# A change to a kernel

A Trainium2 kernel in Tile for eight cores. Each change is traced through the code before it is run; then its result is given, and at the end why.

## The inputs

From the reference program:

~~~python
D_MODEL = 1024
BATCH = 1
SEQ = 1024
DEPTH = 1
RET_HEADS = 4
RET_DK = 128
RET_DV = 256
RET_CHUNK = 128
GLA_HEADS = 4
GLA_DK = 128
GLA_DV = 256
GLA_RANK = 16
GLA_TAU = 16.0
GLA_LOG_GATE_MIN = -1.0
GLA_CHUNK = 64
SWA_Q_HEADS = 16
SWA_KV_HEADS = 4
SWA_HEAD_DIM = 64
SWA_WINDOW = 128
N_BRANCH = 3
BRANCH_WIDTH = RET_HEADS * RET_DV
D_FF = -(-8 * D_MODEL // (3 * 256)) * 256
NORM_EPS = 1e-6
GN_EPS = 1e-5
IN_SPLITS = (
    RET_HEADS * RET_DK, RET_HEADS * RET_DK, RET_HEADS * RET_DV, RET_HEADS * RET_DV,
    GLA_HEADS * GLA_DK, GLA_HEADS * GLA_DK, GLA_HEADS * GLA_DV, GLA_HEADS * GLA_DV, GLA_RANK,
    SWA_Q_HEADS * SWA_HEAD_DIM, SWA_KV_HEADS * SWA_HEAD_DIM, SWA_KV_HEADS * SWA_HEAD_DIM,
    N_BRANCH * D_MODEL,
)
D_IN = sum(IN_SPLITS)
kernel_name = "hybrid_retnet_gla_swa_gated_block"
_drawn_inputs = setup_float32
def setup_float32(seed: int = 0) -> dict:
    key = jax.random.key(0)
    ks = jax.random.split(key, 17)
    f32 = jnp.float32
    def nrm(k, shape, scale):
        return jax.random.normal(k, shape, f32) * scale
    def gain(k, n):
        return 1.0 + nrm(k, (DEPTH, n), 0.05)
    return {
        'x': nrm(ks[0], (BATCH, SEQ, D_MODEL), 1.0),
        'norm_mix_pre': gain(ks[1], D_MODEL),
        'norm_mix_post': gain(ks[2], D_MODEL),
        'w_in': nrm(ks[3], (DEPTH, D_MODEL, D_IN), D_MODEL ** -0.5),
        'ret_norm_w': gain(ks[4], RET_HEADS * RET_DV),
        'ret_norm_b': nrm(ks[5], (DEPTH, RET_HEADS * RET_DV), 0.02),
        'gla_w_alpha2': nrm(ks[6], (DEPTH, GLA_RANK, GLA_HEADS * GLA_DK), GLA_RANK ** -0.5),
        'gla_b_alpha': nrm(ks[7], (DEPTH, GLA_HEADS * GLA_DK), 0.1),
        'gla_norm_w': gain(ks[8], GLA_HEADS * GLA_DV),
        'attn_sinks': nrm(ks[9], (DEPTH, SWA_Q_HEADS), 0.5),
        'w_branch': nrm(ks[10], (DEPTH, N_BRANCH, BRANCH_WIDTH, D_MODEL), BRANCH_WIDTH ** -0.5),
        'w_out': nrm(ks[11], (DEPTH, D_MODEL, D_MODEL), D_MODEL ** -0.5),
        'norm_ffn_pre': gain(ks[12], D_MODEL),
        'norm_ffn_post': gain(ks[13], D_MODEL),
        'ffn_w_gate': nrm(ks[14], (DEPTH, D_MODEL, D_FF), D_MODEL ** -0.5),
        'ffn_w_up': nrm(ks[15], (DEPTH, D_MODEL, D_FF), D_MODEL ** -0.5),
        'ffn_w_down': nrm(ks[16], (DEPTH, D_FF, D_MODEL), D_FF ** -0.5),
    }
def setup_float32(seed=0):
    import zlib
    import numpy as np
    out = dict(_drawn_inputs(seed))
    spreads = {}
    factors = {'ret_norm_b': 4.897, 'attn_sinks': 3.247}
    for name, (base, spread) in spreads.items():
        noise = np.random.default_rng([zlib.crc32(name.encode()), seed]).standard_normal(out[name].shape)
        drawn = base * np.exp(spread * noise) if base else spread * noise
        out[name] = __import__('jax').numpy.asarray(drawn.astype(out[name].dtype))
    for name, factor in factors.items():
        out[name] = (out[name] * factor).astype(out[name].dtype)
    return out
def setup_inputs():
    return {k: jnp.asarray(v).astype(jnp.bfloat16) for k, v in setup_float32(0).items()}
~~~

## The kernel

This version passes the check below. Parts that the changes do not touch are left out, as marked.

~~~python
import math
import concourse.bass as bass
from concourse import mybir
from concourse.replica_groups import get_cc_xor_peer_info
F32 = mybir.dt.float32
BF16 = mybir.dt.bfloat16
I32 = mybir.dt.int32
U8 = mybir.dt.int8
ACT = mybir.ActivationFunctionType
ALU = mybir.AluOpType
AX = mybir.AxisListType
S = 1024
D = 1024
NT = 8
KD = 8
DFF = 2816
NF = DFF // 128
NEG = -1.0e30
GROUP = [list(range(8))]
C_GQ, C_GA, C_SQ, C_SK, C_GATE = 3072, 6144, 6160, 7184, 7696
KB = 1024
Z1 = 87 * KB
Z2 = 127 * KB
ZT = 177 * KB
TOP = 208 * KB - 160
OFF = {}
def _lay(start, items):
    for name, kb in items:
        OFF[name] = int(start)
        start += kb * KB
    return int(start)
# ... lines 32 to 56 left out
_lay(OFF["y"], [("gaT", 2), ("alpha2", 0.25), ("ga_own", 0.25)])
_e = _lay(Z1, [(f"w{a}{i}", 8 if i < 5 else 4) for i in range(6) for a in "gu"])
assert _e <= ZT
_lay(OFF["wg0"], [("every0", 3.5), ("every1", 3.5), ("every2", 3.5), ("every3", 3.5)])
# ... lines 61 to 65 left out
def input_shard_spec():
    head = ("core_b", "hbm")
    return {
        "x": (None, ("core_a", "core_b", "hbm"), None),
        "ret_norm_w": (None, head),
        "ret_norm_b": (None, head),
        "gla_norm_w": (None, head),
        "gla_w_alpha2": (None, None, head),
        "gla_b_alpha": (None, head),
        "attn_sinks": (None, ("core_a", "core_b", "hbm")),
    }
def kernel(tc, ins, outs):
    nc = tc.nc
    out = outs[0]
    ET = mybir.EngineType
    pid_sp = nc.sync.partition_id()
    pid_dve = nc.vector.partition_id()
    pid_act = nc.scalar.partition_id()
    x = ins["x"][0]
    w_in = ins["w_in"][0].rearrange("(k p) c -> p k c", p=128)
# ... lines 86 to 88 left out
    ):
        small = [SMALL0]
        seen = {}
        def kt(shape, dt, name, bufs=1):
            free = math.prod(shape[1:]) * mybir.dt.size(dt)
            off = OFF.get(name, seen.get(name))
            if off is None:
                off = seen[name] = small[0]
                small[0] += -(-free // 32) * 32 * bufs
                assert small[0] <= SMALL1, (name, small[0])
            return keep.tile(shape, dt, name=name, tag=name, bufs=bufs, offset=off)
        def bank(shape, dt=F32, name="mm", tag="mm", bufs=8):
            return psp.tile(shape, dt, name=name, tag=tag, bufs=bufs)
# ... lines 102 to 118 left out
        def h_tile(k, t):
            return hT[k // 2][:, t, k % 2, :]
        def h_half(k, half):
            return hT[k // 2][:, half * 4 : half * 4 + 4, k % 2, :]
        gaT = kt([32, NT, 128], BF16, "gaT")
        kv_all = kt([128, 8, 512], BF16, "kv_all")
        with (
            tc.manual_schedule(engines={ET.PE, ET.Activation, ET.DVE, ET.Pool, ET.SP}),
            tc.collective(
                replica_groups=GROUP,
                shared_outs=[rcvg[:], rcvs[:], rcvl[:], gaT[:], kv_all[:]] + [piece[:] for piece in hT],
                sems=9,
            ) as cc,
        ):
            xcut = ((0, 640), (640, D))
            xo = [kt([128, hi - lo], BF16, f"xo{h}") for h, (lo, hi) in enumerate(xcut)]
            for h, (lo, hi) in enumerate(xcut):
                nc.scalar.dma_start(out=xo[h][:], in_=x[:, lo:hi])
            def feature_tile(k):
                h = k * 128 // xcut[0][1]
                return xo[h][:, k * 128 - xcut[h][0] : (k + 1) * 128 - xcut[h][0]]
            wpre = kt([KD, 128], BF16, "wpre")
            nc.sync.dma_start(
                out=wpre[:], in_=ins["norm_mix_pre"][0].rearrange("(k p) -> k p", p=128)
            )
            wskv = kt([128, KD, 64], BF16, "wskv")
            wga = kt([128, KD, 32], BF16, "wga")
            nc.gpsimd.memset(wga[:], 0.0)
            kv_off = C_SK + (pid_sp % 2) * 256 + (pid_sp // 2) * 64
            nc.sync.dma_start(out=wskv[:], in_=w_in[:, :, bass.ds(kv_off, 64)])
            nc.sync.dma_start(out=wga[:, :, 0:16], in_=w_in[:, :, C_GA : C_GA + 16])
            wsq = kt([128, KD, 128], BF16, "wsq")
            nc.sync.dma_start(out=wsq[:], in_=w_in[:, :, bass.ds(C_SQ + pid_sp * 128, 128)])
            alpha2 = kt([32, 128], BF16, "alpha2")
            nc.gpsimd.memset(alpha2[:], 0.0)
            nc.sync.dma_start(out=alpha2[0:16, :], in_=ins["gla_w_alpha2"][0])
            balpha = kt([128, 1], BF16, "balpha")
            nc.sync.dma_start(out=balpha[:], in_=ins["gla_b_alpha"].rearrange("o p -> p o"))
            sink = kt([128, 2], BF16, "sink")
            nc.sync.dma_start(out=sink[:], in_=ins["attn_sinks"][0:1, :].to_broadcast([128, 2]))
            base_v = (pid_sp // 4) * 3072 + 1024 + (pid_sp % 4) * 256
            wvg = kt([128, KD, 2, 256], BF16, "wvg")
            def load_vg(k):
                for a in range(2):
                    ld = nc.sync.dma_start(
                        out=wvg[:, k : k + 2, a, :],
                        in_=w_in[:, k : k + 2, bass.ds(base_v + 1024 * a, 256)],
                    )
                    first = ld if a == 0 else first
                return first
            load_vg(0)
            def after(ins, sent):
                tc.add_manual_dep(
                    ins.ins, sent.name,
                    mybir.DependencyInfo(
                        mybir.DependencyClass.Sync, mybir.DependencyReason.DATA
                    ),
                    reason="bulk loads behind the messages",
                )
            ones_f = kt([128, 128], BF16, "setup")
            nc.gpsimd.memset(ones_f[:], 1.0)
            nc.gpsimd.memset(mhalf[:], -0.5)
            nc.gpsimd.affine_select(
                out=ident[:], in_=ones_f[:], pattern=[[-1, 128]],
                compare_op=ALU.is_equal, fill=0.0, base=0, channel_multiplier=1,
            )
            scratch = kt([128, 1], F32, "scratch")
            nc.scalar.activation(scratch[:], ident[:, 0:1], ACT.Sqrt)
            smask = kt([128, NT, 128], BF16, "smask")
            nc.vector.memset(smask[:], 1.0)
            nc.vector.memset(smask[:, :, 0:1], 0.0)
            sv = kt([128, NT, 64], BF16, "sv")
            tab = kt([128, 7, 8], F32, "tab")
            nc.gpsimd.memset(tab[:], 0.0)
            nc.gpsimd.memset(tab[:, 0, 0:4], 1.0)
            nc.gpsimd.memset(tab[:, 1, 4:8], 1.0)
            nc.gpsimd.memset(tab[:, 3, 0:4], 1e-5)
            nc.gpsimd.memset(tab[:, 6, 0:4], 1e30)
            nc.gpsimd.memset(tab[:, 3, 4:8], 1e-6)
            rx = kt([128, 8], F32, "ssx")
            jk = kt([128, xcut[0][1]], BF16, "junka")
            nc.scalar.activation(jk[:], xo[0][:], ACT.Square, accum_out=rx[:, 0:1])
            jk = kt([128, D - xcut[0][1]], BF16, "junkv")
            nc.vector.scalar_tensor_tensor(
                out=jk[:], in0=xo[1][:], scalar=1.0, in1=xo[1][:], op0=ALU.mult, op1=ALU.mult,
                accum_out=rx[:, 1:2],
            )
            nc.gpsimd.tensor_scalar(rx[:, 2:3], rx[:, 0:1], 1.0 / D, 1e-6, ALU.mult, ALU.add)
            nc.scalar.activation(
                rx[:, 3:4], rx[:, 1:2], ACT.Sqrt, scale=1.0 / D, bias=rx[:, 2:3]
            )
            warm = bank([128, 512])
            for _ in range(4):
                nc.tensor.matmul(warm[:], lhsT=ident[:], rhs=smask[:, 0:4, :], start=True, stop=True)
            wpre_f = kt([128, KD], F32, "wpre_f")
            wps = bank([128, KD], BF16)
            nc.tensor.transpose(wps[:], wpre[:], ident[0:KD, 0:KD])
            diag = kt([128, 128], BF16, "diag")
            nc.vector.reciprocal(rx[:, 4:5], rx[:, 3:4])
            nc.vector.tensor_scalar_mul(diag[:], ident[:], rx[:, 4:5])
            nc.scalar.copy(wpre_f[:], wps[:])
            incx, hos = [], []
            for i in range(4):
                ho = kt([128, 2, 128], BF16, f"ho{i}")
                for j in range(2):
                    k = 2 * i + j
                    tp = bank([128, 128])
                    nc.tensor.matmul(
                        tp[:], lhsT=feature_tile(k), rhs=diag[:], start=True, stop=True
                    )
                    if j == 0:
                        nc.vector.tensor_scalar_mul(ho[:, j, :], tp[:], wpre_f[:, k : k + 1])
                    else:
                        nc.scalar.activation(
                            ho[:, j, :], tp[:], ACT.Copy, scale=wpre_f[:, k : k + 1]
                        )
                hos.append(ho)
            def send_h(i):
                incx.append(
                    cc.remote_dma_broadcast_einops(
                        hT[i][:], hos[i][:], remote_sem=cc.sems[3 + i],
                        repeat="R p k t -> S p R k t",
                    )
                )
            send_h(0)
            send_h(1)
            gps = bank([32, 128])
            for k in range(KD):
                nc.tensor.matmul(
                    gps[:], lhsT=wga[:, k, :], rhs=hos[k // 2][:, k % 2, :],
                    start=(k == 0), stop=(k == KD - 1),
                )
            ga_own = kt([32, 128], BF16, "ga_own")
            nc.vector.tensor_copy(ga_own[:], gps[:])
            inca = cc.remote_dma_broadcast_einops(
                gaT[:], ga_own[:], remote_sem=cc.sems[7], repeat="R p t -> S p R t"
            )
            send_h(2)
            sent = nc.cur_bb.bb.instructions[-1]
            send_h(3)
            cc.wait_inc(cc.sems[7], inca, acquire=[gaT[:]])
            for i in range(4):
                cc.wait_inc(cc.sems[3 + i], incx[i], acquire=[hT[i][:]])
            for k in range(2, KD, 2):
                ld = load_vg(k)
                if k == 2:
                    after(ld, sent)
            def proj(lhs_of_k, half, m=128):
                ps = bank([m, 512])
                for k in range(KD):
                    nc.tensor.matmul(
                        ps[:].rearrange("p (a c) -> p a c", a=4), lhsT=lhs_of_k(k),
                        rhs=h_half(k, half), start=(k == 0), stop=(k == KD - 1),
                    )
                return slice(half * 512, (half + 1) * 512), ps
            for h in range(2):
                tp = bank([128, 4, 128], BF16)
                for j in range(4):
                    nc.tensor.transpose(tp[:, j, :], feature_tile(h * 4 + j), ident[:])
                nc.scalar.copy(xoT[:, h * 4 : h * 4 + 4, :], tp[:])
            nc.scalar.activation(scratch[:], ident[:, 0:1], ACT.Exp)
            pid_store = nc.partition_id([ET.SP, ET.Activation])
            nc.gpsimd.memset(ones[:], 1.0 / D)
            for c, n in ((2, 64), (4, 32)):
                fc = fold[c][:, 0:n]
                nc.gpsimd.tensor_add(fc, ident[:, 0:n], ident[:, n : 2 * n])
                for j in range(2, c):
                    nc.gpsimd.tensor_add(fc, fc, ident[:, j * n : j * n + n])
                nc.gpsimd.tensor_scalar_mul(fc, fc, 1.0 / D)
                for j in range(1, c):
                    nc.gpsimd.tensor_copy(fold[c][:, j * n : j * n + n], fc)
            nc.gpsimd.memset(eps4[:], 4e-6)
            nc.gpsimd.memset(eps1[:], 1e-6)
            for h in range(4):
                nc.gpsimd.memset(tab[:, 2, h : h + 1], math.log1p(-(2.0 ** (-5 - h))))
            for q in range(16):
                nc.gpsimd.memset(
                    tab[:, 4 + q % 2, q // 2 : q // 2 + 1], -(2.0 ** (-8.0 * (q + 1) / 16))
                )
            cst = kt([128, 7], F32, "cst")
            nc.vector.tensor_copy(
                cst[:], tab[:, :, bass.ds(pid_dve, 1)].rearrange("p a o -> p (a o)")
            )
            sel_ret, sel_gla, zcap, eps_h = (cst[:, i : i + 1] for i in range(4))
            zoff = kt([128, 1], F32, "zoff")
            nc.gpsimd.tensor_copy(zoff[:], balpha[:])
            nc.gpsimd.tensor_add(zoff[:], zoff[:], cst[:, 6:7])
            nsel_ret = kt([128, 1], F32, "nsel_ret")
            nc.gpsimd.tensor_scalar_mul(nsel_ret[:], sel_ret, -1.0)
            hsel = kt([128, 2], F32, "hsel")
            nc.gpsimd.tensor_scalar_mul(hsel[:], cst[:, 0:2], 0.5)
            dist_i = kt([128, 256], I32, "dist_i")
            nc.gpsimd.iota(dist_i[:], pattern=[[-1, 256]], base=128, channel_multiplier=1)
            dist = kt([128, 256], F32, "dist")
            nc.gpsimd.tensor_copy(dist[:], dist_i[:])
            bias = kt([128, 2, 256], F32, "bias")
            for a in range(2):
                nc.gpsimd.tensor_scalar_mul(bias[:, a, :], dist[:], cst[:, 4 + a : 5 + a])
            nc.gpsimd.affine_select(
                out=bias[:], in_=bias[:], pattern=[[0, 2], [-1, 256]],
                compare_op=ALU.is_ge, fill=NEG, base=128, channel_multiplier=1,
            )
            nc.gpsimd.affine_select(
                out=bias[:], in_=bias[:], pattern=[[0, 2], [1, 256]],
                compare_op=ALU.is_ge, fill=NEG, base=-1, channel_multiplier=-1,
            )
            sink_f = kt([128, 2], F32, "sink_f")
            nc.gpsimd.tensor_copy(sink_f[:], sink[:])
            kps = bank([128, 4, 128])
            qps = [bank([128, 4, 128]) for _ in range(2)]
            skT = kt([128, S], BF16, "skT")
            svT = kt([128, 512], BF16, "svT")
            zm = kt([128, S], F32, "zm")
            def log_decay():
                for half in range(2):
                    ps = bank([128, 512])
                    sl = slice(half * 512, (half + 1) * 512)
                    nc.tensor.matmul(
                        ps[:], lhsT=alpha2[:],
                        rhs=gaT[:, half * 4 : half * 4 + 4, :].rearrange("p a c -> p (a c)"),
                        start=True, stop=True,
                    )
                    nc.vector.tensor_scalar(zm[:, sl], ps[:], zoff[:], -16.0, ALU.add, ALU.max)
                nc.scalar.activation(zm[:], zm[:], ACT.Exp, scale=-1.0)
                nc.scalar.activation(zm[:], zm[:], ACT.Ln, bias=1.0)
            def keys_values(i):
                for k in (2 * i, 2 * i + 1):
                    for half in range(2):
                        nc.tensor.matmul(
                            kps[half * 64 : half * 64 + 64, :, :], lhsT=wskv[:, k, :],
                            rhs=h_half(k, half), start=(k == 0), stop=(k == KD - 1),
                        )
            def queries(i):
                for half in range(2):
                    for k in (2 * i, 2 * i + 1):
                        nc.tensor.matmul(
                            qps[half][:], lhsT=wsq[:, k, :], rhs=h_half(k, half),
                            start=(k == 0), stop=(k == KD - 1),
                        )
            keys_values(0)
            queries(0)
            log_decay()
            queries(1)
            keys_values(1)
            keys_values(2)
            queries(2)
            keys_values(3)
            xkv = kt([128, 512], BF16, "xkv")
            kv_made = nc.vector.tensor_copy(xkv[:], kps[:].rearrange("p a c -> p (a c)"))
            inckv = cc.remote_dma_broadcast_einops(
                kv_all[:], xkv[:], remote_sem=cc.sems[8], repeat="R p t -> S p R t"
            )
            cc.wait_inc(cc.sems[8], inckv, acquire=[kv_all[:]])
            queries(3)
            lnw = kt([128, 3, 256], BF16, "lnw")
            for i, nm in enumerate(("ret_norm_w", "ret_norm_b", "gla_norm_w")):
                ld = nc.sync.dma_start(
                    out=lnw[:, i, :], in_=ins[nm][0:1, :].to_broadcast([128, 256])
                )
                if i == 0:
                    after(ld, kv_made.ins)
            base_sp = (pid_sp // 4) * 3072 + (pid_sp % 4) * 128
            wqk = kt([128, KD, 2, 128], BF16, "wqk")
            for a in (1, 0):
                nc.sync.dma_start(
                    out=wqk[:, :, a, :], in_=w_in[:, :, bass.ds(base_sp + 512 * a, 128)]
                )
            wgt = kt([128, KD, 3, 128], BF16, "wgt")
            nc.sync.dma_start(
                out=wgt[:].rearrange("p k n c -> p k (n c)"),
                in_=w_in[:, :, bass.ds(C_GATE + pid_sp * 384, 384)],
            )
            w_eff = kt([128, 256], BF16, "w_eff")
            b_eff = kt([128, 256], BF16, "b_eff")
            w_tmp = kt([128, 256], F32, "w_tmp")
            nc.gpsimd.tensor_scalar_mul(w_tmp[:], lnw[:, 0, :], hsel[:, 0:1])
            nc.gpsimd.tensor_scalar_mul(b_eff[:], lnw[:, 1, :], hsel[:, 0:1])
            cmask = kt([128, 4, 128], U8, "cmask")
            ones_u = kt([128, 4, 128], U8, "ones_u")
            nc.gpsimd.memset(ones_u[:], 1)
            nc.gpsimd.affine_select(
                out=cmask[:], in_=ones_u[:], pattern=[[0, 4], [1, 128]],
                compare_op=ALU.is_ge, fill=0.0, base=0, channel_multiplier=-1,
            )
            AT = kt([128, NT, 128], BF16, "AT")
            nc.gpsimd.memset(AT[:], 0.0)
            def load_branch(n):
                wbr[n] = kt([128, KD, D], BF16, f"wbr{n}")
                nc.sync.dma_start(
                    out=wbr[n][:], in_=ins["w_branch"][0, n].rearrange("(k p) d -> p k d", p=128)
                )
            load_branch(2)
            load_branch(0)
            sqT = kt([128, S], BF16, "sqT")
            for half in range(2):
                sl = slice(half * 512, (half + 1) * 512)
                ps = qps[half][:].rearrange("p a c -> p (a c)")
                nc.scalar.mul(sqT[:, sl], ps, 0.125)
            vt = kt([128, NT, 256], BF16, "vt")
            ga_t = kt([128, NT, 256], BF16, "ga_t")
            gb_t = kt([128, NT, 256], BF16, "gb_t")
            def vg_proj(t):
                ps = bank([128, 2, 256])
                for k in range(KD):
                    nc.tensor.matmul(
                        ps[:].rearrange("p a c -> p (a c)"),
                        lhsT=h_tile(k, t),
                        rhs=wvg[:, k, :, :].rearrange("p a c -> p (a c)"),
                        start=(k == 0), stop=(k == KD - 1),
                    )
                return ps
            def vg_out(t, ps):
                nc.scalar.copy(vt[:, t, :], ps[:, 0, :])
                th = kt([128, 256], BF16, "th", bufs=2)
                nc.scalar.activation(th[:], ps[:, 1, :], ACT.Tanh, scale=0.5)
                gs = kt([128, 256], BF16, "gs", bufs=4)
                nc.vector.scalar_tensor_tensor(
                    out=gs[:], in0=th[:], scalar=1.0, in1=ps[:, 1, :],
                    op0=ALU.add, op1=ALU.mult,
                )
                nc.gpsimd.tensor_mul(ga_t[:, t, :], gs[:], w_eff[:])
                nc.gpsimd.tensor_mul(gb_t[:, t, :], gs[:], b_eff[:])
            class Window:
                def __init__(self, g):
                    self.g = g
                def scores(self):
# ... lines 445 to 450 left out
                    for j2 in range(2):
                        pair = [bank([128, 2, 256]) for _ in range(2)]
                        k0s = [0 if g * 4 + j2 * 2 + jj > 0 else 128 for jj in range(2)]
                        for jj, k0 in enumerate(k0s):
                            n = g * 4 + j2 * 2 + jj
# ... lines 456 to 476 left out
                    )
                def exps(self, lo, hi):
                    for i in range(lo, hi):
                        k0 = 0 if self.g * 4 + i // 2 > 0 else 128
                        nc.scalar.activation(
                            self.P[:, i, k0:], self.L[:, i, k0:], ACT.Exp,
                            bias=self.nm[:, i : i + 1], accum_out=self.sm[:, i : i + 1],
                        )
                    if hi == 8:
                        nc.scalar.activation(self.es[:], self.es[:], ACT.Exp)
                def flip(self):
                    g = self.g
                    self.PT = kt([128, 8, 2, 128], BF16, "PT")
                    for j2 in range(2):
                        pt = bank([128, 4, 2, 128], BF16)
                        for i2 in range(4):
                            i = j2 * 4 + i2
                            for kb in range(2):
                                if g * 4 + i // 2 > 0 or kb == 1:
# ... lines 496 to 498 left out
                                    )
                        if g == 0 and j2 == 0:
                            nc.scalar.copy(self.PT[:, 0:2, 1, :], pt[:, 0:2, 1, :])
                            nc.scalar.copy(self.PT[:, 2:4, :, :], pt[:, 2:4, :, :])
                        else:
                            nc.scalar.copy(self.PT[:, j2 * 4 : j2 * 4 + 4, :, :], pt[:])
                def values(self):
                    g = self.g
                    po = bank([128, 8, 64])
                    for i in range(8):
                        n = g * 4 + i // 2
                        for kb in range(0 if n > 0 else 1, 2):
                            nc.tensor.matmul(
                                po[:, i, :], lhsT=self.PT[:, i, kb, :], rhs=sv[:, n - 1 + kb, :],
# ... lines 513 to 520 left out
                def emit(self):
                    pt = bank([128, 4, 128], BF16)
                    for j in range(4):
                        nc.tensor.transpose(
                            pt[:, j, :],
                            self.ob[:, 2 * j : 2 * j + 2, :].rearrange("p a d -> p (a d)"), ident[:],
                        )
                    nc.scalar.copy(msgs[:, self.g * 4 : (self.g + 1) * 4, :], pt[:])
# ... lines 529 to 535 left out
            for half in range(2):
                sl, hs = slice(half * 512, (half + 1) * 512), slice(half * 64, half * 64 + 64)
                for eng, pid, a in ((nc.vector, pid_dve, 0), (nc.scalar, pid_act, 1)):
                    copy = eng.tensor_copy if a == 0 else eng.copy
                    copy(
                        skT[a * 64 : a * 64 + 64, sl],
# ... lines 542 to 587 left out
            def k_proj(half):
                sl, ps = proj(lambda k: wqk[:, k, 1, :], half)
                nc.vector.tensor_mul(kiT[:, sl], ps[:], einv[:, sl])
            def q_proj(half):
                sl, ps = proj(lambda k: wqk[:, k, 0, :], half)
                nc.vector.scalar_tensor_tensor(
                    out=qdT[:, sl], in0=ps[:], scalar=128.0 ** -0.5, in1=edec[:, sl],
                    op0=ALU.mult, op1=ALU.mult,
                )
# ... lines 597 to 612 left out
            def flip_k():
                pst = bank([128, NT, 128], BF16)
                for c in range(NT):
                    nc.tensor.transpose(pst[:, c, :], kiT[:, c * 128 : (c + 1) * 128], ident[:])
                nc.vector.tensor_copy(kit[:], pst[:])
            def intra(g):
                ps = bank([128, 4, 128])
                for j in range(4):
                    sl = slice((g * 4 + j) * 128, (g * 4 + j + 1) * 128)
                    nc.tensor.matmul(
                        ps[:, j, :], lhsT=kiT[:, sl], rhs=qdT[:, sl], start=True, stop=True
                    )
                nc.vector.copy_predicated(AT[:, g * 4 : (g + 1) * 4, :], cmask[:], ps[:])
            def state(c):
# ... lines 627 to 629 left out
                if c == 0:
                    nc.vector.tensor_copy(st[:], ps[:])
                else:
                    nc.vector.scalar_tensor_tensor(
                        out=st[:], in0=lin["st"][:], scalar=fs[:, c - 1 : c], in1=ps[:],
# ... lines 635 to 658 left out
            def head_stats(g):
                cs = slice(2 * g, 2 * g + 2)
                m2 = kt([128, 2], F32, "m2", bufs=2)
                nc.vector.scalar_tensor_tensor(
                    out=m2[:], in0=mv[:, cs, 0], scalar=sel_gla, in1=mv[:, cs, 0],
                    op0=ALU.mult, op1=ALU.mult,
                )
                nc.vector.scalar_tensor_tensor(
                    out=m2[:], in0=m2[:], scalar=eps_h, in1=mv[:, cs, 1],
                    op0=ALU.add, op1=ALU.add,
                )
                nc.gpsimd.tensor_tensor(rs[:, cs], m2[:], mhalf[:, 0:2], ALU.pow)
            def head_scale(g):
# ... lines 672 to 677 left out
                for j in range(2):
# ... lines 679 to 683 left out
                    )
                    lin["y", g].append(y)
            def head_gate(g):
                for j in range(2):
                    c, y = 2 * g + j, lin["y", g][j]
                    nc.vector.tensor_mul(y[:], y[:], ga_t[:, c, :])
                for j in range(2):
                    c, y = 2 * g + j, lin["y", g][j]
                    nc.vector.tensor_add(y[:], y[:], gb_t[:, c, :])
            def head_flip(g):
                tp = bank([128, 2, 2, 128], BF16)
                for j in range(2):
                    for b in range(2):
                        nc.tensor.transpose(
                            tp[:, j, b, :], lin["y", g][j][:, b * 128 : (b + 1) * 128], ident[:]
                        )
                nc.scalar.copy(msgl[:, 2 * g : 2 * g + 2, :, :], tp[:])
            def gates(n, half):
                _, ps = proj(lambda k: wgt[:, k, n, :], half)
                nc.scalar.activation(
                    msgg[:, half * 4 : (half + 1) * 4, n, :],
                    ps[:].rearrange("p (a c) -> p a c", a=4), ACT.Tanh, scale=0.5,
                )
            FG = [(0, 4), (4, 4), (8, 4), (12, 4), (16, 4), (20, 2)]
# ... lines 708 to 711 left out
            def load_ffn(i):
                f0, nf = FG[i]
                for d, v_, a in ((wg, vg, "g"), (wu, vu, "u")):
                    d[i] = kt([128, KD, nf * 128], BF16, f"w{a}{i}")
                    yield nc.sync.dma_start(out=d[i][:], in_=v_[:, :, f0 * 128 : (f0 + nf) * 128])
            def load_down(i):
                f0, nf = FG[i]
                wd[i] = kt([128, nf, D], BF16, f"wd{i}")
                return nc.sync.dma_start(out=wd[i][:], in_=vd[:, f0 : f0 + nf, :])
            wout = kt([128, KD, D], BF16, "wout")
            nc.sync.dma_start(
                out=wout[:], in_=ins["w_out"][0].rearrange("(k p) d -> p k d", p=128)
            )
            load_branch(1)
            for c, wp in wpost.items():
                n, w = 128 // c, D // c
                for j in range(c):
                    nc.sync.dma_start(
                        out=wp[j * n : j * n + n, :],
                        in_=ins["norm_ffn_post"][0:1, j * w : j * w + w].to_broadcast([n, w]),
                    )
            for tl, nm in ((wpostT, "norm_mix_post"), (wpre2T, "norm_ffn_pre")):
                nc.sync.dma_start(out=tl[:], in_=ins[nm][0].rearrange("(k p) -> p k", p=128))
            flip_k()
            w1.flip()
# ... lines 737 to 794 left out
        with tc.manual_schedule(engines={ET.PE, ET.Activation, ET.DVE, ET.Pool}):
            one = ident[:, 0:1]
            scratch = kt([128, 1], F32, "scratch")
            tc.keep_in_program_order(nc.scalar.activation(scratch[:], one, ACT.Sqrt))
            HT = 64
            halves = (slice(0, HT), slice(HT, 128))
            wpost_e = kt([128, KD, HT], BF16, "wpost_e")
            wpre2_e = kt([128, KD, HT], BF16, "wpre2_e")
            for e, w in ((wpost_e, wpostT), (wpre2_e, wpre2T)):
                tc.keep_in_program_order(
                    nc.gpsimd.tensor_copy(e[:], w[:].unsqueeze(2).to_broadcast([128, KD, HT]))
                )
            mT = kt([128, KD, 128], BF16, "mT")
            ms = kt([128, KD, 128], F32, "ms")
            x1T = kt([128, KD, 128], BF16, "x1T")
            h2T = kt([128, KD, 128], BF16, "h2T")
            lo4, hi4, all8 = slice(0, 4), slice(4, 8), slice(0, 8)
            def branch(n, ps, dbs, sl):
                for j, db in enumerate(range(dbs.start, dbs.stop)):
                    for k in range(KD):
                        rhs = rcvs[:, k, sl] if n == 2 else rcvl[:, n * 4 + k // 2, k % 2, sl]
                        nc.tensor.matmul(
                            ps[:, j, :], lhsT=wbr[n][:, k, db * 128 : (db + 1) * 128], rhs=rhs,
                            start=(k == 0), stop=(k == KD - 1),
                        )
            def gated(n, ps, dbs, sl, dst):
                nc.vector.scalar_tensor_tensor(
                    out=dst, in0=rcvg[:, n * 8 + dbs.start : n * 8 + dbs.stop, sl], scalar=1.0,
                    in1=ps, op0=ALU.add, op1=ALU.mult,
                )
            def product(n, row, dbs, adder=nc.gpsimd):
                ps = bank([128, 4, HT])
                branch(n, ps, dbs, row.sl)
                mm2 = kt([128, 4, HT], F32, "mm2", bufs=4)
                at = (slice(None), dbs, row.sl)
                def gate():
                    gated(n, ps[:], dbs, row.sl, mm2[:])
                def add():
                    if n == 0:
                        adder.tensor_add(ms[at], ms[at], mm2[:])
                    else:
                        nc.vector.tensor_add(mT[at], ms[at], mm2[:])
                return gate, add
            class Row:
                def __init__(self, a):
                    self.a, self.sl = a, halves[a]
                def w_out(self):
                    self.y = bank([128, KD, HT])
                    for ks in (range(0, 4), range(4, KD)):
                        for db in range(KD):
                            for k in ks:
                                nc.tensor.matmul(
                                    self.y[:, db, :], lhsT=wout[:, k, db * 128 : (db + 1) * 128],
                                    rhs=mT[:, k, self.sl], start=(k == 0 and db == 0),
                                    stop=(k == KD - 1 and db == KD - 1),
                                )
                def square(self, src):
                    self.sq = kt([128, KD, HT], BF16, "sg", bufs=2)
                    nc.scalar.activation(self.sq[:], src, ACT.Square)
                def mean(self, eps):
                    ps = bank([128, HT])
                    for k in range(KD):
                        nc.tensor.matmul(
                            ps[:], lhsT=ones[:], rhs=self.sq[:, k, :],
                            start=(k == 0), stop=(k == KD - 1),
                        )
                    self.q = kt([128, HT], F32, "rq", bufs=2)
                    nc.scalar.activation(self.q[:], ps[:], ACT.Sqrt, bias=eps[:])
                def rstd(self):
                    self.r = kt([128, HT], BF16, "rb", bufs=2)
                    with nc.allow_low_precision(reason="scales a bf16 row"):
                        nc.vector.reciprocal(self.r[:], self.q[:])
                def normed(self, out, x, n):
                    nc.vector.tensor_mul(
                        out, x, self.r[:].unsqueeze(1).to_broadcast([128, n, HT])
                    )
                def weigh(self):
                    self.square(self.y[:])
                    self.yw = kt([128, KD, HT], BF16, "ywT", bufs=2)
                    nc.vector.tensor_mul(self.yw[:], self.y[:], wpost_e[:])
                def residual(self):
                    x1 = x1T[:, :, self.sl]
                    self.rstd()
                    self.normed(self.yw[:], self.yw[:], KD)
                    nc.vector.tensor_add(x1, self.yw[:], xoT[:, :, self.sl])
                    self.square(x1)
                def weigh2(self):
                    self.x1w = kt([128, KD, HT], BF16, "x1wT", bufs=2)
                    nc.vector.tensor_mul(self.x1w[:], x1T[:, :, self.sl], wpre2_e[:])
                def finish(self):
                    self.rstd()
                    for ks in (lo4, hi4):
                        self.normed(h2T[:, ks, self.sl], self.x1w[:, ks, :], 4)
            for dbs in (lo4, hi4):
                ps = bank([128, 4, 128])
                branch(2, ps, dbs, slice(0, 128))
                gated(2, ps[:], dbs, slice(0, 128), ms[:, dbs, :])
            ra, rb = Row(0), Row(1)
            for n in (0, 1):
                for dbs in (lo4, hi4):
                    for step in product(n, ra, dbs):
                        step()
            ra.w_out()
            ra.weigh()
            for step in product(0, rb, lo4):
                step()
            ra.mean(eps4)
            g0, a0 = product(0, rb, hi4, nc.vector)
            g1, a1 = product(1, rb, lo4)
            ra.residual()
            g0()
            g1()
            a1()
            a0()
            g2, a2 = product(1, rb, hi4)
            g2()
            a2()
            ra.mean(eps1)
            ra.weigh2()
            rb.w_out()
            ra.finish()
            rb.weigh()
            hid = kt([128, NF, 128], BF16, "hid")
            class Group:
                def __init__(self, i, sl=slice(0, 128)):
                    self.i, self.sl, self.n = i, sl, sl.stop - sl.start
                    self.p = {}
                def mm(self, a):
                    w = (wg, wu)[a][self.i]
                    if self.n == 128:
                        self.p[a] = bank([128, 4, 128])
                    else:
                        if a == 0:
                            self.both = bank([128, 2, 4, self.n])
                        self.p[a] = self.both[:, a, :, :]
                    for j in range(FG[self.i][1]):
                        for k in range(KD):
                            nc.tensor.matmul(
                                self.p[a][:, j, :], lhsT=w[:, k, j * 128 : (j + 1) * 128],
                                rhs=h2T[:, k, self.sl], start=(k == 0), stop=(k == KD - 1),
                            )
                def act(self):
                    f0, nf = FG[self.i]
                    sg = kt([128, 4, self.n], BF16, "sg", bufs=2)
                    nc.scalar.activation(sg[:, 0:nf, :], self.p[0][:, 0:nf, :], ACT.Silu)
                    nc.vector.tensor_mul(
                        hid[:, f0 : f0 + nf, self.sl], sg[:, 0:nf, :], self.p[1][:, 0:nf, :]
                    )
            early = [Group(i, ra.sl) for i in (4, 1, 0)]
            early[0].mm(0)
            rb.mean(eps4)
            rb.residual()
            early[0].mm(1)
            early[1].mm(0)
            rb.weigh2()
            early[1].mm(1)
            rb.mean(eps1)
            rb.finish()
            early[2].mm(0)
            early[2].mm(1)
            for g in early:
                g.act()
            for i in (4, 1, 0):
                g = Group(i, rb.sl)
                for a in range(2):
                    g.mm(a)
                g.act()
            for i in (2, 3, 5):
                g = Group(i)
                for a in range(2):
                    g.mm(a)
                g.act()
            tc.keep_in_program_order(nc.scalar.activation(scratch[:], one, ACT.Sqrt))
            class Last:
                def __init__(self, i, t0, n):
                    self.i, self.sl, self.n = i, slice(t0, t0 + n), n
                    self.parts, self.w = 128 // n, D * n // 128
                    self.ps = bank([128, self.w])
                    self.r = kt([128, 2], F32, "n3", bufs=2)
                    self.s = kt([128, 1], BF16, "n3s", bufs=2)
                def residual(self):
                    tp = bank([128, self.w // 128, 128], BF16)
                    for j in range(self.w // 128):
                        for c in range(self.parts):
                            nc.tensor.transpose(
                                tp[c * self.n : c * self.n + self.n, j, :],
                                x1T[:, c * self.w // 128 + j, self.sl], ident[:],
                            )
                    self.x1 = kt([128, self.w], BF16, f"x1f{self.i}")
                    nc.scalar.copy(self.x1[:], tp[:].rearrange("p j c -> p (j c)"))
                def mm(self, fr):
                    for f in fr:
                        for c in range(self.parts):
                            nc.tensor.matmul(
                                self.ps[c * self.n : c * self.n + self.n, :],
                                lhsT=hid[:, f, self.sl],
                                rhs=wd[f // 4][:, f % 4, c * self.w : c * self.w + self.w],
                                start=(f == 0), stop=(f == NF - 1),
                            )
                def square(self):
                    jk = kt([128, self.w], BF16, "sg", bufs=2)
                    with nc.allow_low_precision(reason="partial sums enter a bf16 product"):
                        nc.scalar.activation(
                            jk[:], self.ps[:], ACT.Square, accum_out=self.s[:]
                        )
                    self.yw = kt([128, self.w], F32, f"yw{self.i}")
                    nc.vector.tensor_mul(self.yw[:], self.ps[:], wpost[self.parts][:])
                def finish(self):
                    ms_ = bank([128, 1])
                    nc.tensor.matmul(
                        ms_[:], lhsT=fold[self.parts][:], rhs=self.s[:], start=True, stop=True
                    )
                    nc.scalar.activation(self.r[:, 0:1], ms_[:], ACT.Sqrt, bias=eps1[:])
                    nc.vector.reciprocal(self.r[:, 1:2], self.r[:, 0:1])
                    for lo in range(0, self.w, 256):
                        cs = slice(lo, lo + 256)
                        nc.vector.scalar_tensor_tensor(
                            out=fin[self.i][:, cs], in0=self.yw[:, cs], scalar=self.r[:, 1:2],
                            in1=self.x1[:, cs], op0=ALU.mult, op1=ALU.add,
                        )
            batches = ((0, 64), (64, 32), (96, 32))
            fin = [kt([128, D * n // 128], BF16, f"fin{i}") for i, (_, n) in enumerate(batches)]
            lasts = [Last(i, t0, n) for i, (t0, n) in enumerate(batches)]
            for last in lasts:
                last.residual()
            for i, last in enumerate(lasts):
                f0 = 0
                if i > 0:
                    f0 = 6 if i == 1 else 8
                    last.mm(range(0, f0))
                    lasts[i - 1].finish()
                last.mm(range(f0, NF))
                last.square()
            lasts[-1].finish()
        sends = ((0, 0), (0, 256), (1, 0), (2, 0))
        every = [kt([128, 7, 256], BF16, f"every{h}") for h in range(len(sends))]
        with tc.collective(
            replica_groups=GROUP, shared_outs=[e[:] for e in every], sems=len(sends)
        ) as cc:
            for arm in tc.SwitchCoreId([ET.Pool]):
                rank = arm.logical % 8
                if rank == 0:
                    cc.wait_entry_barrier(synchronizes=[])
                    for h in range(len(sends)):
                        cc.wait_inc(cc.sems[h], 80, acquire=[every[h][:]])
                else:
                    peer = get_cc_xor_peer_info(arm.logical, rank, node_id_4=arm.node_id_4)
                    for h, (i, lo) in enumerate(sends):
                        cc.remote_dma(
                            every[h][:, rank - 1, :], fin[i][:, lo : lo + 256], remote_sem=cc.sems[h],
                            pid=peer.peer_pid, routing_id=peer.peer_routing_id,
                            dma_engine_mask=peer.peer_dma_mask,
                        )
            with tc.If(pid_store == 0):
                for h, (i, lo) in enumerate(sends):
                    t0, n = batches[i]
                    parts = 128 // n
                    rows = out[0].rearrange("(r t) (c d) -> c t r d", r=8, c=parts)[
                        :, t0 : t0 + n, :, :
                    ]
                    final = i == len(batches) - 1
                    if lo == 0:
                        eng = nc.scalar if final else nc.sync
                        eng.dma_start(out=rows[:, :, 0, :], in_=fin[i][:])
                    for c in range(parts):
                        eng = nc.scalar if final and 2 * c >= parts else nc.sync
                        eng.dma_start(
                            out=rows[c, :, 1:8, lo : lo + 256],
                            in_=every[h][c * n : c * n + n, :, :],
                        )
~~~

## The check

Each version is built for the chip and then run in the instruction-level simulator with its race detector on. The run must end, and the outputs must be finite and agree with the reference within bounds. A version can fail by a data race, a semaphore race, a deadlock, NaN or inf, wrong values, a read of memory that it has not written, or a refusal by the build. The simulator fills memory that was never written with NaN and refuses most reads of bytes that still belong to an earlier tile. Tile gives a tile its slot at its first write; tiles of one tag take their slots in the order in which the code first writes them, while other ready work may be reordered; a deadlock over slots is found when the kernel is built.

## Change 1, to the kernel above

~~~diff
--- before.py
+++ after.py
@@ -277,7 +277,6 @@
                     nc.tensor.transpose(tp[:, j, :], feature_tile(h * 4 + j), ident[:])
                 nc.scalar.copy(xoT[:, h * 4 : h * 4 + 4, :], tp[:])
             nc.scalar.activation(scratch[:], ident[:, 0:1], ACT.Exp)
-            pid_store = nc.partition_id([ET.SP, ET.Activation])
             nc.gpsimd.memset(ones[:], 1.0 / D)
             for c, n in ((2, 64), (4, 32)):
                 fc = fold[c][:, 0:n]
@@ -964,6 +963,8 @@
                 for a in range(2):
                     g.mm(a)
                 g.act()
+                if i == 2:
+                    pid_store = nc.partition_id([ET.SP, ET.Activation])
             tc.keep_in_program_order(nc.scalar.activation(scratch[:], one, ACT.Sqrt))
             class Last:
                 def __init__(self, i, t0, n):
@@ -1054,11 +1055,14 @@
                     ]
                     final = i == len(batches) - 1
                     if lo == 0:
-                        eng = nc.scalar if final else nc.sync
-                        eng.dma_start(out=rows[:, :, 0, :], in_=fin[i][:])
+                        tc.keep_in_program_order(
+                            nc.sync.dma_start(out=rows[:, :, 0, :], in_=fin[i][:])
+                        )
                     for c in range(parts):
-                        eng = nc.scalar if final and 2 * c >= parts else nc.sync
-                        eng.dma_start(
-                            out=rows[c, :, 1:8, lo : lo + 256],
-                            in_=every[h][c * n : c * n + n, :, :],
-                        )
+                        eng = nc.scalar if final and c % 2 else nc.sync
+                        tc.keep_in_program_order(
+                            eng.dma_start(
+                                out=rows[c, :, 1:8, lo : lo + 256],
+                                in_=every[h][c * n : c * n + n, :, :],
+                            )
+                        )
~~~

### Trace

1. Hunks, in order.
   - Hunk 1 removes `pid_store = nc.partition_id([ET.SP, ET.Activation])` from the first `manual_schedule` block, after the Exp table warm-up. It touches registers on SP and ACT; no tile.
   - Hunk 2 puts the same call in the loop `for i in (2, 3, 5)`, under `if i == 2`, after `g.act()`, inside the second `manual_schedule`, whose engines are PE, Activation, DVE and Pool. SP is not among them.
   - Hunk 3 moves the last batch's own-row store from ACT to SP, changes the ACT share from `2 * c >= parts` to `c % 2`, and wraps every store in `tc.keep_in_program_order`. It touches `fin`, `every`, `out` and the SP and ACT queues.

2. Is `pid_store` defined before its first use, exactly once? The loop trips are i = 2, 3, 5. At i = 2 the condition holds and the name is bound; at 3 and 5 nothing happens. All of this is one Python function, `kernel`, and the printed reader is `with tc.If(pid_store == 0) as` used in the final collective, after the whole second block. In the printed lines between the old and new place, the others read are `pid_sp`, `pid_dve` and `pid_act`, which are made at the top. Left-out lines 737 to 794 could name `pid_store`, but its purpose is the stores, and nothing printed suggests another reader. Bound before use.

3. Is the value still right on both engines? The call names SP and Activation, and the `If` body issues only `nc.sync.dma_start` and `nc.scalar.dma_start`. So the engines that branch are the engines that load. The Pool engine's choice goes through `tc.SwitchCoreId([ET.Pool])` and does not use this value. Only core 0 takes the body, as before.

4. Can ACT's load be harmful between its neighbours? On ACT it follows the Silu of group 2 and comes before the Silu of group 3. It writes a register only; `sg` (two slots), `hid` and the PSUM banks are not named. The Silu reads `self.p[0]`, and the release of that bank waits on the Silu, not on the register load. If the load is slow it delays group 3's Silu, and PE meanwhile can run into bank slots; that is delay, not a cycle, because the load needs nothing from PE or DVE.

5. Does SP lack of manual ordering matter? In the second block SP has no fixed order, so the load on SP may move among other SP work, such as remaining bulk loads. It depends on no tile. The `If` is a separate control-flow unit, and what is inside cannot be interleaved with what is outside; its condition reads `pid_store`, the register that the load writes, so the load lies before the branch. The top-level `pid_sp = nc.sync.partition_id()` is likewise a load made outside any manual block. How the builder treats one call that covers a manual engine and a free one is not visible; no line forbids it.

6. Hunk 3, the loop by hand. `batches` give n = 64, 32, 32, thus parts = 2, 4, 4; `sends` are (0,0), (0,256), (1,0), (2,0).
   - h = 0: i = 0, lo = 0: SP stores `fin[0]`, then c = 0, 1 from `every[0]` partitions 0:64 and 64:128.
   - h = 1: lo = 256: no own store; SP stores c = 0, 1 from `every[1]`.
   - h = 2: SP stores `fin[1]`, then c = 0..3 from `every[2]`, partitions 0:32 up to 96:128.
   - h = 3: final is true. SP stores `fin[2]`, c = 0 and c = 2; ACT stores c = 1 and c = 3.
   Every (h, c) still appears once. The destinations and sources are the same expressions as before, so only the issuing queue differs: the old split was c = 0, 1 on SP and 2, 3 plus `fin[2]` on ACT. Coverage of `out` is unchanged.

7. Could two stores overlap in DRAM? Own rows use r = 0, the others use `1:8`. Within h = 0 and h = 1 the columns are 0:256 and 256:512 of each c. For batches the t ranges are 0:64, 64:96, 96:128. These are disjoint, so the lack of order between SP and ACT DMAs, which the Trainium skill stresses (placing DMAs on one queue does not order their completion), does no harm here.

8. Does each store still wait for its data? `fin[2]` is written by DVE in `Last.finish`; both former ACT and new SP issuers are other engines, and Tile's tracked read-after-write gives SP a wait. `every[h]` is written remotely; `cc.wait_inc(cc.sems[h], 80, acquire=[every[h][:]])` on Pool makes the tile available, and the reader's dependency comes from that acquire. The moved readers c = 1 (now ACT) and c = 2 (now SP) carry the same dependency by tile, whatever the engine. No increment, threshold or clear is edited.

9. Can forced order on SP deadlock? SP's order is h = 0, 1, 2, 3. Pool on rank 0 waits sems 0, 1, 2, 3 in that order. Senders issue h in that order, and their data, `fin[0]`, `fin[1]`, `fin[2]`, are finished in that order too. The sends need nothing from core 0's stores. On core 0, `fin` is computed before the collective and does not depend on SP stores. An SP store at h blocked on `every[h]` waits only on Pool and peers, so there is no cycle. ACT has only c = 1, 3 of h = 3.

10. Is `keep_in_program_order` legal on a DMA, inside `If`, outside a `manual_schedule`? The printed uses are on `nc.scalar.activation` and `nc.gpsimd.tensor_copy`, inside a manual block. `dma_start` returns the same kind of handle, since `after(ld, sent)` uses `ld.ins`. A builder assertion about the surrounding context cannot be excluded from the printed lines, but none is shown.

11. Operand rules for the queues: SP and ACT are both HWDGE issuers, plain copies of bf16 to bf16, with no transpose, and with no cast, as the Trainium skill requires for that path. Partition ranges of 32 at 32 and 64 are ordinary DMA sources.

12. Weighing. No memory access is new; coverage, waits and semaphore counts hold. The riskiest new access is SP's read of `fin[2]` and of `every[3]` at c = 2, closed by the tile dependency and by `cc.wait_inc(cc.sems[h], 80, acquire=[every[h][:]])`. What remains is the builder's acceptance of the pinned DMAs in the `If` and of the mixed partition-id load. The forecast is a pass; a refusal or a build-time ordering cycle would be the likeliest failure.

Verdict before the run: it passes the check (chance of passing: 79 in 100).

### Result

The version passed the check.

## Why change 1 passed

A near version deadlocked:

~~~text
concourse.bass_interp.DeadlockException: Deadlock detected!
Core 0, ins I-4629, InstDMACopy from kernel.py::1059 deadlocked waiting for instruction I-4631, InstDMACopy from kernel.py::1063 to start in instruction I-4629
Core 0, ins I-4630, InstDMACopy from kernel.py::1063 deadlocked waiting for instruction I-4631, InstDMACopy from kernel.py::1063 to start in instruction I-4630
Core 0, ins I-4631, InstDMACopy from kernel.py::1063 deadlocked waiting for instruction I-4630, InstDMACopy from kernel.py::1063 to start in instruction I-4631
Core 0, ins I-4634, InstDMACopy from kernel.py::1059 deadlocked waiting for instruction I-4638, InstDMACopy from kernel.py::1063 to start in instruction I-4634
[cut]
~~~

From that version to this one:

~~~diff
--- before.py
+++ after.py
@@ -1055,10 +1055,11 @@
                     ]
                     final = i == len(batches) - 1
-                    stores = []
                     if lo == 0:
-                        stores.append(nc.sync.dma_start(out=rows[:, :, 0, :], in_=fin[i][:]))
+                        tc.keep_in_program_order(
+                            nc.sync.dma_start(out=rows[:, :, 0, :], in_=fin[i][:])
+                        )
                     for c in range(parts):
                         eng = nc.scalar if final and c % 2 else nc.sync
-                        stores.append(
+                        tc.keep_in_program_order(
                             eng.dma_start(
                                 out=rows[c, :, 1:8, lo : lo + 256],
@@ -1066,4 +1067,2 @@
                             )
                         )
-                    for store in stores:
-                        tc.keep_in_program_order(store)
~~~

The easiest place to break was the pinning of the stores to program order. Here every `tc.keep_in_program_order(...)` wraps its own `dma_start`, so each store is pinned before the next one is traced. Order then runs only backwards, to stores already made.

The near version differs only there: it gathered an h's stores in `stores` and pinned them afterwards with `for store in stores`. Its message shows forward edges. I-4629, the own-row store, and I-4630 both wait for I-4631 to start, while I-4631 waits for I-4630. That pair is a cycle. I-4634 waits for I-4638, four later, as the own-row store and four c stores of h = 2 would give. The likely rule, read from the message, is that a late pin ties a store to the newest other one on the queue at the time of the call. The builder's code is not printed.

The rest holds. SP takes `fin[2]` and c = 0, 2 of the last batch, ACT takes c = 1, 3, with destinations unchanged. `cc.wait_inc(cc.sems[h], 80, acquire=[every[h][:]])` executes nothing itself; the later reads of `every[h]` wait for the count. `pid_store` is set at i = 2, before `tc.If(pid_store == 0)`. The pass is a simulator result; the chip was not run.

The trace in hindsight. Step 9 looked for the right danger, a cycle, but never asked when the pin is applied, and that decides the near version. Step 12 named "a build-time ordering cycle" without that cause.

Steps 8 and 9 hold false words: "on Pool makes the tile available", "Pool on rank 0 waits sems 0, 1, 2, 3 in that order" and "waits only on Pool and peers". By default `wait_inc` executes nothing and holds no engine; each later reader of `every[h]` waits for the count itself.

Step 2 misquotes "`with tc.If(pid_store == 0) as`"; the code has no `as`.

The result settles step 10 (pinned DMAs inside `If` are accepted), step 5 (the mixed SP and ACT load) and step 2's doubt about left-out readers. Step 10 had left its point open.

To carry over. When stores are pinned with `tc.keep_in_program_order`, check that each pin is made as its instruction is issued, before the next store on that queue is traced. Pinning a collected list afterwards deadlocked here.
